# Transformer block with four attention variants, gated output and residual

A Trainium2 kernel in Tile, and a series of changes to it. Each change is traced through the code, then its result is given.

The kernel normalises a 512 × 1024 input, projects it with `w_in`, runs four attention groups of four heads each (`"s"` stick-breaking, `"f"` forgetting, `"m"` full with a relative bias, `"w"` sliding window), gates the heads and adds the `w_out` product to the input. Float32 operands are split into a float32r high part and a low part, so most products are three TensorE matmuls (`mm3`) accumulated in PSUM. ScalarE makes the high parts and the table functions, VectorE the low parts and reductions, GpSimd the weight low parts and masks, and loads go through `nc.sync`. Tiles come from pools in which tiles of one tag share `bufs` slots, and the framework derives the semaphores from the tile accesses. At the end `order_engines` simulates the traced instructions on the host and fixes each engine's order with `add_manual_dep` edges.

## The inputs

The reference program's inputs, by name, type and shape:

~~~text
x: float32 [1, 512, 1024]
norm_gain: float32 [1, 1024]
w_in: float32 [1, 1024, 3844]
b_forget: float32 [1, 4]
fox_qk_gain: float32 [1, 2, 64]
moba_qk_gain: float32 [1, 2, 64]
swa_qk_gain: float32 [1, 2, 64]
sinks: float32 [1, 4]
w_out: float32 [1, 1024, 1024]
rel_bias: float32 [32, 8]
~~~

## The kernel

This version passes the check below.

~~~python
from contextlib import ExitStack
import numpy as np
import concourse.bass as bass
import concourse.tile as tile
from concourse import mybir
from concourse.masks import make_identity
from concourse._compat import with_exitstack
F32 = mybir.dt.float32
F32R = mybir.dt.float32r
BF16 = mybir.dt.bfloat16
AF = mybir.ActivationFunctionType
ALU = mybir.AluOpType
AX = mybir.AxisListType
P = 128
T = 512
D = 1024
NT = T // P
NK = D // P
HD = 64
EPS = 1e-6
NEG = -1e30
LSIZE = 640
NRAW = 3
CUT = 2
XCUT = 2
XLO = lambda t, h: False
XSQ = lambda t, h: False
NPJ = 3
NSC = 2
NTP = 2
NW = 5
NV = 8
RATE = 6.0
POOLLO = lambda n: True
OUTU = 1.0
ORDER = "fqk fvf sg fg mqk mv mg wg wqkv"
NNAT = 4
WPRIO = 0
FQK, FVF, FG = 0, 512, 772
MQK, MV, MG = 1028, 1540, 1796
SQK, SV, SG = 2052, 2564, 2820
WQKV, WG = 3076, 3588
def _segoff(i):
    return sum(P * (NT - a) for a in range(i))
@with_exitstack
def block_kernel(ctx, tc, x, w_in, w_out, norm_gain, b_forget, fox_gain, moba_gain, swa_gain,
                 sinks, rel_ext, onehot, out):
    nc = tc.nc
    ctx.enter_context(nc.allow_non_contiguous_dma(reason="small vectors and bias bands"))
    slots = {}
    class Pool:
        def __init__(self, name, **kw):
            self.name = name
            self.pool = ctx.enter_context(tc.tile_pool(name=name, bufs=1, **kw))
        def tile(self, shape, dtype, tag, name, bufs=1):
            t = self.pool.tile(shape, dtype, tag=tag, name=name, bufs=bufs)
            slots[t.name] = (self.name + "." + tag, bufs, len(slots))
            return t
    pool = Pool
    cp = pool("const")
    wp = pool("w")
    sb = pool("sb")
    ps = pool("ps", space=bass.MemoryType.PSUM)
    dp = pool("dram", space=bass.MemoryType.DRAM)
    def pj(name):
        return ps.tile([P, 512], F32, tag="pj", name=name, bufs=NPJ)
    def sc(name):
        return ps.tile([P, 512], F32, tag="sc", name=name, bufs=NSC)
    def tp(name):
        return ps.tile([P, 512], F32, tag="tp", name=name, bufs=NTP)
    def pv(name):
        return ps.tile([P, 512], F32, tag="pv", name=name, bufs=1)
    def hi_copy(dst, src, scale=1.0):
        nc.scalar.activation(dst, src, AF.Copy if isinstance(scale, float) else AF.Identity,
                             scale=scale)
    def lo_part(dst, src, hi, scale=1.0):
        if isinstance(scale, float) and scale == 1.0:
            nc.vector.tensor_tensor(dst, src, hi.bitcast(F32), op=ALU.subtract)
        else:
            nc.vector.scalar_tensor_tensor(dst, src, scale, hi.bitcast(F32), op0=ALU.mult,
                                           op1=ALU.subtract)
    nc.scalar.preload_act_table_set("natural_log_exp_and_others")
    grow = cp.tile([NK, P], F32, tag="grow", name="grow")
    nc.sync.dma_start(grow, norm_gain.rearrange("a (k p) -> (a k) p", p=P))
    ident = cp.tile([P, P], F32, tag="ident", name="ident")
    make_identity(nc, ident)
    eps = cp.tile([P, 1], F32, tag="eps", name="eps")
    nc.vector.memset(eps, EPS)
    one = cp.tile([P, 1], F32, tag="one", name="one")
    nc.vector.memset(one, 1.0)
    class WSet:
        def __init__(self, name, c0, n):
            self.name, self.c0, self.n = name, c0, n
            self.kn = 2 if n > 300 else 4 if n == 256 else 3
            self.ks = [(k, min(k + self.kn, NK)) for k in range(0, NK, self.kn)]
            self.ch = {}
        def src(self, c):
            k0, k1 = self.ks[c]
            v = w_in[k0 * P:k1 * P, self.c0:self.c0 + self.n]
            return v.rearrange("(a p) n -> p a n", p=P), (k1 - k0, self.n)
        def get(self, k):
            c, kk = k // self.kn, k % self.kn
            return self.ch[c][0][:, kk, :], self.ch[c][1][:, kk, :]
    class OSet:
        name, ks = "o", [(k, k + 1) for k in range(NK)]
        ch = {}
        def src(self, c):
            r0 = erow[eorder[c][0]] + eorder[c][1] * P
            return w_out[r0:r0 + P, None, :].rearrange("p a n -> p a n"), (1, D)
    eorder = [("s", 0), ("s", 1), ("f", 0), ("f", 1), ("m", 0), ("m", 1), ("w", 0), ("w", 1)]
    erow = {"f": 0, "m": 256, "s": 512, "w": 768}
    oset = OSet()
    order = [WSet("sv", SV, 256), WSet("sqk", SQK, 512), WSet("fqk", FQK, 512),
             WSet("fvf", FVF, 260), WSet("mqk", MQK, 512), WSet("mv", MV, 256),
             WSet("sg", SG, 256), WSet("fg", FG, 256), WSet("mg", MG, 256),
             WSet("wg", WG, 256), WSet("wqkv", WQKV, 512), oset]
    byname = {o.name: o for o in order}
    order = [byname[n] for n in ("sv sqk " + ORDER + " o").split()]
    sets = {s.name: s for s in order}
    chunks = [(s, c) for s in order for c in range(len(s.ks))]
    raws = {}
    wstate = {"raw": 0, "split": 0}
    def load_raw():
        n = wstate["raw"]
        if n == len(chunks):
            return
        wstate["raw"] += 1
        s, c = chunks[n]
        src, (ka, nn) = s.src(c)
        raw = wp.tile([P, 1024], F32, tag="raw", name=f"raw_{s.name}{c}", bufs=NRAW)
        rv = raw[:, :ka * nn].rearrange("p (a b) -> p a b", b=nn)
        cut = CUT if n < 2 else 1
        for a0 in range(0, ka, ka // cut):
            nc.sync.dma_start(rv[:, a0:a0 + ka // cut], src[:, a0:a0 + ka // cut])
        raws[s.name, c] = rv
    def advance():
        n = wstate["split"]
        if n == len(chunks):
            return
        wstate["split"] += 1
        s, c = chunks[n]
        with tc.high_priority(offset=WPRIO if n >= NW else 0):
            while wstate["raw"] < min(n + NRAW, len(chunks)):
                load_raw()
            rv = raws.pop((s.name, c))
            nn = rv.shape[2]
            if s is oset and c >= NW:
                big = sb.tile([P, 2, D], F32R, tag="xh" if c < NW + 2 else "xl", name=f"wo{c}",
                              bufs=2)
                hi, lo = big[:, 0, :], big[:, 1, :]
            else:
                hi = wp.tile([P, 1024], F32R, tag="wh", name=f"wh_{s.name}{c}", bufs=NW)
                lo = wp.tile([P, 1024], F32R, tag="wl", name=f"wl_{s.name}{c}", bufs=NW)
            w = rv.shape[1] * nn
            hv = hi[:, :w].rearrange("p (a b) -> p a b", b=nn)
            lv = lo[:, :w].rearrange("p (a b) -> p a b", b=nn)
            ka = rv.shape[1]
            cut = CUT if n < 2 else 1
            for a0 in range(0, ka, ka // cut):
                a = slice(a0, a0 + ka // cut)
                hi_copy(hv[:, a], rv[:, a])
                if POOLLO(n):
                    nc.gpsimd.tensor_tensor(lv[:, a], rv[:, a], hv[:, a].bitcast(F32),
                                            op=ALU.subtract)
                else:
                    lo_part(lv[:, a], rv[:, a], hv[:, a])
            s.ch[c] = (hv, lv)
    xt = []
    for t in range(NT):
        xt.append([])
        for h in range(2):
            a = sb.tile([P, 512], F32, tag="gy", name=f"x{t}{h}", bufs=8)
            nc.sync.dma_start(a, x[t * P:(t + 1) * P, h * 512:(h + 1) * 512])
            xt[t].append(a)
            if t == 0:
                load_raw()
    while wstate["raw"] < NRAW:
        load_raw()
    gcol = cp.tile([P, NK], F32, tag="gcol", name="gcol")
    pt = tp("gT")
    nc.tensor.transpose(pt[:, :NK], grow, ident[:NK, :NK])
    nc.vector.tensor_copy(gcol, pt[:, :NK])
    def rsqrt(ms, scale, add, shape, name):
        r0 = cp.tile(shape, F32, tag="rs0" + str(shape[1]), name=f"r0{name}", bufs=2)
        m = cp.tile(shape, F32, tag="rsm" + str(shape[1]), name=f"rm{name}", bufs=2)
        u = cp.tile(shape, F32, tag="rsu" + str(shape[1]), name=f"ru{name}", bufs=2)
        nc.vector.tensor_scalar(m, ms, scale, add, op0=ALU.mult, op1=ALU.add)
        nc.scalar.activation(r0, m, AF.Ln)
        nc.scalar.activation(r0, r0, AF.Exp, scale=-0.5)
        nc.vector.scalar_tensor_tensor(u, r0, -0.5, r0, op0=ALU.mult, op1=ALU.mult)
        nc.vector.tensor_tensor(u, u, m, op=ALU.mult)
        return r0, u, m
    def newton(dst, r0, u):
        nc.vector.scalar_tensor_tensor(dst, u, 1.5, r0, op0=ALU.add, op1=ALU.mult)
    rx = cp.tile([P, NT], F32, tag="rx", name="rx")
    ex = cp.tile([P, NT], F32, tag="ex", name="ex")
    xh = [sb.tile([P, 4, T], F32R, tag="xh", name=f"xh{i}", bufs=2) for i in range(2)]
    xl = [sb.tile([P, 4, T], F32R, tag="xl", name=f"xl{i}", bufs=2) for i in range(2)]
    def x_norm(t):
        ms = cp.tile([P, 2], F32, tag="xms", name=f"xms{t}", bufs=2)
        for h in range(2):
            junk = sb.tile([P, 512], F32, tag="wk", name=f"xj{t}{h}", bufs=3)
            if XSQ(t, h):
                nc.vector.tensor_tensor_reduce(junk, xt[t][h], xt[t][h], scale=1.0, scalar=0.0,
                                               op0=ALU.mult, op1=ALU.add,
                                               accum_out=ms[:, h:h + 1])
            else:
                nc.scalar.activation(junk, xt[t][h], AF.Square, accum_out=ms[:, h:h + 1])
        nc.vector.tensor_tensor(ms[:, 0:1], ms[:, 0:1], ms[:, 1:2], op=ALU.add)
        r0, u, m = rsqrt(ms[:, 0:1], 1.0 / D, EPS, [P, 1], f"x{t}")
        newton(rx[:, t:t + 1], r0, u)
        nc.vector.tensor_scalar(ex[:, t:t + 1], m, EPS, None, op0=ALU.mult)
    for t in range(NT):
        for h in range(2):
            xs = xt[t][h]
            pt = tp(f"xT{t}{h}")
            for k in range(4):
                nc.tensor.transpose(pt[:, k * P:(k + 1) * P],
                                    xs[:, k * P:(k + 1) * P], ident)
            cut = XCUT if t == 0 else 1
            xg = sb.tile([P, 4, P], F32, tag="pm", name=f"xg{t}{h}", bufs=2)
            for k in range(0, 4, 4 // cut):
                ks = slice(k, k + 4 // cut)
                pk = pt.rearrange("p (k c) -> p k c", c=P)[:, ks]
                hv = xh[h][:, ks, t * P:(t + 1) * P]
                lv = xl[h][:, ks, t * P:(t + 1) * P]
                g = gcol[:, 4 * h:4 * h + 4][:, ks, None]
                nc.vector.tensor_tensor(xg[:, ks], pk, g.to_broadcast([P, 4 // cut, P]),
                                        op=ALU.mult)
                hi_copy(hv, xg[:, ks])
                if XLO(t, h):
                    nc.gpsimd.tensor_tensor(lv, xg[:, ks], hv.bitcast(F32), op=ALU.subtract)
                else:
                    lo_part(lv, xg[:, ks], hv)
            if t == 0:
                advance()
        if t > 0:
            advance()
        x_norm(t)
    while wstate["split"] < NW:
        advance()
    rrow = cp.tile([P, T], F32, tag="rrow", name="rrow")
    def r_row():
        pt = tp("rT")
        for t in range(NT):
            nc.tensor.matmul(pt[:, t * P:(t + 1) * P], rx[:, t:t + 1].to_broadcast([P, P]), ident,
                             start=True, stop=True)
        nc.vector.tensor_copy(rrow, pt)
    def X(k):
        return xh[k // 4][:, k % 4, :], xl[k // 4][:, k % 4, :]
    def col_gain(src, name, scale):
        g = cp.tile([P, 2], F32, tag=f"g{name}", name=f"g{name}")
        for h in range(2):
            nc.sync.dma_start(g[h * 64:(h + 1) * 64, :], src.rearrange("a d -> d a"))
        nc.gpsimd.tensor_scalar(g[:, 0:1], g[:, 0:1], scale, None, op0=ALU.mult)
        return g
    bf = cp.tile([P, 4], F32, tag="bf", name="bf")
    nc.sync.dma_start(bf, b_forget.to_broadcast([P, 4]))
    sk = cp.tile([P, 4], F32, tag="sk", name="sk")
    nc.sync.dma_start(sk, sinks.to_broadcast([P, 4]))
    nsk = cp.tile([P, 4], F32, tag="nsk", name="nsk")
    nc.gpsimd.tensor_scalar(nsk, sk, -1.0, None, op0=ALU.mult)
    gain = {"f": col_gain(fox_gain, "f", HD ** -0.5), "m": col_gain(moba_gain, "m", HD ** -0.5),
            "w": col_gain(swa_gain, "w", HD ** -0.5)}
    def mm3(dst, ah, al, bh, bl, first, last):
        nc.tensor.matmul(dst, ah, bh, start=first, stop=False)
        nc.tensor.matmul(dst, ah, bl, start=False, stop=False)
        nc.tensor.matmul(dst, al, bh, start=False, stop=last)
    def proj(name, step, nsteps, natural):
        s = sets[name]
        a = pj(f"p_{name}{step}")
        if natural:
            a = a[:, :s.n]
        c = slice(step * P, (step + 1) * P)
        for k in range(NK):
            h, l = X(k)
            wh, wl = s.get(k)
            if natural:
                mm3(a, h[:, c], l[:, c], wh, wl, k == 0, k == NK - 1)
            else:
                mm3(a, wh[:, c], wl[:, c], h, l, k == 0, k == NK - 1)
            if step == nsteps - 1 and k + 1 in [e for _, e in s.ks]:
                advance()
        return a
    def qk_nat(g, t, a, nkv):
        nat = sb.tile([P, 512], F32, tag="nat", name=f"nat_{g}{t}", bufs=NNAT)
        nh = 4 + nkv
        av = a[:, :nh * 64].rearrange("p (h d) -> p h d", d=HD)
        sq = sb.tile([P, nh, HD], F32, tag="wk", name=f"sq_{g}{t}", bufs=3)
        nc.scalar.activation(sq, av, AF.Square)
        ms = cp.tile([P, nh], F32, tag="qms", name=f"qms_{g}{t}", bufs=2)
        nc.vector.tensor_reduce(ms, sq, axis=AX.X, op=ALU.add)
        r, u, _ = rsqrt(ms, 1.0 / HD, ex[:, t:t + 1], [P, nh], f"{g}{t}")
        newton(r, r, u)
        if nkv == 4:
            nv = nat[:, :512].rearrange("p (h d) -> p h d", d=HD)
            nc.vector.tensor_tensor(nv, av, r[:, :, None].to_broadcast([P, 8, HD]), op=ALU.mult)
        else:
            qv = nat[:, 0:256].rearrange("p (h d) -> p h d", d=HD)
            kv = nat[:, 256:512].rearrange("p (h r d) -> p h r d", r=2, d=HD)
            nc.vector.tensor_tensor(qv, av[:, :4], r[:, 0:4, None].to_broadcast([P, 4, HD]),
                                    op=ALU.mult)
            nc.vector.tensor_tensor(kv, av[:, 4:, None, :].to_broadcast([P, nkv, 2, HD]),
                                    r[:, 4:, None, None].to_broadcast([P, nkv, 2, HD]),
                                    op=ALU.mult)
        return nat
    def v_split(g, j, a):
        vt = sb.tile([P, 512], F32R, tag="v", name=f"v_{g}{j}", bufs=NV)
        src = a.rearrange("p (h d) -> p h d", d=HD)
        o = vt[:, :2 * a.shape[1]].rearrange("p (h s d) -> p h s d", s=2, d=HD)
        r = rx[:, j:j + 1]
        hi_copy(o[:, :, 0, :], src, r)
        lo_part(o[:, :, 1, :], src, o[:, :, 0, :], r)
        return vt
    LO_, UP = slice(0, 64), slice(64, 128)
    def sl(s, rows):
        return s if isinstance(s, float) else s[rows]
    def q_pair(g, pr, pt):
        s = HD ** -0.5 if g == "s" else gain[g][:, 0:1]
        Q = []
        for h, (mine, other) in enumerate(((LO_, UP), (UP, LO_))):
            q = sb.tile([P, T], F32R, tag="qs", name=f"qs_{g}{pr}{h}", bufs=4)
            hi_copy(q[mine], pt[mine], sl(s, mine))
            lo_part(q[other], pt[mine], q[mine], sl(s, mine))
            Q.append(q)
        return Q
    def k_pair(g, pr, pt):
        s = 1.0 if g == "s" else gain[g][:, 1:2]
        kh = [sb.tile([P, T], F32R, tag="kh", name=f"kh_{g}{pr}{h}", bufs=4) for h in range(2)]
        kl = sb.tile([P, T], F32R, tag="kl", name=f"kl_{g}{pr}", bufs=2)
        hi_copy(kh[0], pt, s)
        lo_part(kl, pt, kh[0], s)
        hi_copy(kh[1][UP], pt[UP], sl(s, UP))
        hi_copy(kh[1][LO_], pt[UP], sl(s, UP))
        hi_copy(kh[0][UP], pt[LO_], sl(s, LO_))
        return [(kh[h], kl[r], r) for h, r in enumerate((LO_, UP))]
    def k_shared(g, kv, pt):
        s = gain[g][:, 1:2]
        kh = sb.tile([P, T], F32R, tag="kh", name=f"kh_{g}{kv}", bufs=4)
        kl = sb.tile([P, T], F32R, tag="kl", name=f"kl_{g}{kv}", bufs=2)
        hi_copy(kh, pt, s)
        lo_part(kl, pt, kh, s)
        return [(kh, kl[r], r) for r in (LO_, UP)]
    def qk_heads(g, src, nkv):
        if g == "s":
            return [(Q[h], K[h]) for Q, K in src for h in range(2)]
        res = []
        for pr in range(2):
            pt = []
            for c0, n in ((pr * P, "q"), (256 + pr * P, "k")):
                a = tp(f"{n}T_{g}{pr}")
                for t in range(NT):
                    nc.tensor.transpose(a[:, t * P:(t + 1) * P], src[t][:, c0:c0 + P], ident)
                pt.append(a)
            Q = q_pair(g, pr, pt[0])
            K = (k_pair if nkv == 4 else k_shared)(g, pr, pt[1])
            res += [(Q[h], K[h]) for h in range(2)]
        return res
    gates = {}
    ytile = {}
    def finish_head(g, h, pt_, V, vcol):
        acc = pv(f"o_{g}{h}")
        js = list(range(NT - 1, -1, -1))
        for n, j in enumerate(js):
            th, tl, (i0, i1) = pt_[j]
            lhs = V[j][:, vcol:vcol + 128]
            dst = acc[:, i0 * P:i1 * P]
            nc.tensor.matmul(dst, lhs, th, start=(n == 0), stop=False, skip_group_check=True)
            nc.tensor.matmul(dst, lhs, tl, start=False, stop=(n == len(js) - 1),
                             skip_group_check=True)
        return acc
    def out_half(g, h, acc):
        if h % 2 == 0:
            held[g, h // 2] = sb.tile([P, T], F32, tag="yh", name=f"oc_{g}{h // 2}", bufs=9)
        oc = held[g, h // 2]
        main, low = (slice(0, 64), slice(64, 128)) if h % 2 == 0 else (slice(64, 128),
                                                                       slice(0, 64))
        lc = sb.tile([P, T], F32, tag="lc", name=f"lc_{g}{h}", bufs=1)
        nc.scalar.activation(lc[main], acc[low], AF.Copy)
        nc.vector.tensor_tensor(oc[main], acc[main], lc[main], op=ALU.add)
    def pair_out(g, pr, oc):
        e = (g, pr)
        nc.gpsimd.tensor_tensor(oc, oc, gates[e], op=ALU.mult)
        yh = sb.tile([P, T], F32R, tag="yh", name=f"yh_{g}{pr}", bufs=9)
        yl = sb.tile([P, T], F32R, tag="gy", name=f"yl_{g}{pr}", bufs=8)
        hi_copy(yh, oc)
        lo_part(yl, oc, yh)
        ytile[e] = (yh, yl)
    def scores(g, h, i, n, Q, K):
        s = sc(f"s_{g}{h}{i}")[:, :n]
        c = slice(i * P, (i + 1) * P)
        kh, kl, r = K
        nc.tensor.matmul(s, Q[:, c], kh[:, i * P:i * P + n], start=True, stop=False)
        nc.tensor.matmul(s, Q[r, c], kl[:, i * P:i * P + n], start=False, stop=True)
        return s
    def pt_tiles(g, h, pm, blocks):
        res = {}
        for j in range(NT - 1, -1, -1):
            isee = [i for i in range(j + 1) if j - i < blocks[i][1]]
            n = len(isee) * P
            pt = tp(f"pT_{g}{h}{j}")[:, :n]
            for a, i in enumerate(isee):
                o = blocks[i][0] + (j - i) * P
                nc.tensor.transpose(pt[:, a * P:(a + 1) * P], pm[:, o:o + P], ident)
            th = sb.tile([P, n], F32R, tag=f"pth{j}", name=f"pth_{g}{h}{j}", bufs=1)
            tl = sb.tile([P, n], F32R, tag=f"ptl{j}", name=f"ptl_{g}{h}{j}", bufs=1)
            hi_copy(th, pt)
            lo_part(tl, pt, th)
            res[j] = (th, tl, (isee[0], isee[-1] + 1))
            yield res
    def softmax_head(g, h, Q, K, V, vcol, bias, nblk):
        pm = sb.tile([P, 1280], F32, tag="pm", name=f"pm_{g}{h}", bufs=2)
        off, blocks = 0, {}
        for i in range(NT):
            w = nblk(i)
            n = w * P
            blocks[i] = (off, w)
            s = scores(g, h, i, n, Q, K)
            seg = pm[:, off:off + n]
            nm = cp.tile([P, 1], F32, tag="nm", name=f"nm_{g}{h}{i}", bufs=4)
            sm = cp.tile([P, 1], F32, tag="sm", name=f"sm_{g}{h}{i}", bufs=4)
            init = nsk[:, h:h + 1] if g == "w" else 3.0e38
            nc.vector.tensor_tensor_reduce(seg, s, bias(i, n), scale=-1.0, scalar=init,
                                           op0=ALU.add, op1=ALU.min, accum_out=nm)
            nc.scalar.activation(seg, seg, AF.Exp, scale=-1.0, bias=nm, accum_out=sm)
            if g == "w":
                es = cp.tile([P, 1], F32, tag="es", name=f"es_{g}{h}{i}", bufs=2)
                nc.scalar.activation(es, sk[:, h:h + 1], AF.Exp, bias=nm)
                nc.vector.tensor_tensor(sm, sm, es, op=ALU.add)
            nc.vector.reciprocal(sm, sm)
            nc.vector.tensor_scalar(seg, seg, sm, None, op0=ALU.mult)
            off += n
            yield
        for res in pt_tiles(g, h, pm, blocks):
            yield
        out_half(g, h, finish_head(g, h, res, V, vcol))
        yield
    def sb_head(g, h, Q, K, V, vcol):
        pm = sb.tile([P, 1280], F32, tag="pm", name=f"pm_{g}{h}", bufs=2)
        blocks = {}
        for i in range(NT):
            n = (NT - i) * P
            off = _segoff(i)
            blocks[i] = (off, NT - i)
            z = scores(g, h, i, n, Q, K)
            seg = pm[:, off:off + n]
            l = sb.tile([P, T], F32, tag="wk", name=f"l_{h}{i}", bufs=3)[:, :n]
            nc.scalar.activation(l, z, AF.Abs)
            nc.scalar.activation(l, l, AF.Exp, scale=-1.0)
            nc.scalar.activation(l, l, AF.Ln, bias=one)
            nc.vector.scalar_tensor_tensor(l, z, 0.0, l, op0=ALU.max, op1=ALU.add)
            nc.gpsimd.affine_select(l[:, :P], l[:, :P], pattern=[[1, P]], base=-1,
                                    channel_multiplier=-1, compare_op=ALU.is_ge, fill=0.0)
            nc.vector.tensor_tensor_scan(seg, l, l, 0.0, ALU.add, ALU.bypass)
            nc.vector.tensor_tensor(seg, z, seg, op=ALU.subtract)
            nc.gpsimd.affine_select(seg[:, :P], seg[:, :P], pattern=[[1, P]], base=-1,
                                    channel_multiplier=-1, compare_op=ALU.is_ge, fill=NEG)
            nc.scalar.activation(seg, seg, AF.Exp)
            yield
        for res in pt_tiles(g, h, pm, blocks):
            yield
        out_half(g, h, finish_head(g, h, res, V, vcol))
        yield
    held = {}
    done_pairs = []
    def attention(g, nats, V, nkv):
        if g == "f":
            yield from fox_prep()
        for h, (Q, K) in enumerate(qk_heads(g, nats, nkv)):
            vcol = (h if nkv == 4 else h // 2) * 128
            if g == "s":
                yield from sb_head(g, h, Q, K, V, vcol)
            else:
                if g == "f":
                    fox_bias(h)
                    bias = lambda i, n, h=h: fxb[h, i][:, :n]
                    nblk = lambda i: NT - i
                elif g == "m":
                    load_band("m", h, T, "band", 2)
                    bias = lambda i, n, h=h: band["m", h][:, :n]
                    nblk = lambda i: NT - i
                else:
                    load_band("w", h, 256, "band", 2)
                    bias = lambda i, n, h=h: band["w", h][:, :n]
                    nblk = lambda i: min(2, NT - i)
                yield from softmax_head(g, h, Q, K, V, vcol, bias, nblk)
            if h % 2 == 1:
                if g == "w":
                    pair_out(g, h // 2, held[g, h // 2])
                else:
                    done_pairs.append((g, h // 2))
                yield
    fsp = cp.tile([P, NT, 4], F32, tag="fsp", name="fsp")
    scol = cp.tile([P, NT, 4], F32, tag="scol", name="scol")
    fxb = {}
    fbc = {}
    def fox_prep():
        v = cp.tile([P, NT, 4], F32, tag="fv", name="fv")
        nc.vector.tensor_tensor(v, fsp, bf[:, None, :].to_broadcast([P, NT, 4]), op=ALU.add)
        nc.vector.tensor_scalar(v, v, -1.0, None, op0=ALU.mult)
        l = cp.tile([P, NT, 4], F32, tag="fl", name="fl")
        nc.scalar.activation(l, v, AF.Abs)
        nc.scalar.activation(l, l, AF.Exp, scale=-1.0)
        nc.scalar.activation(l, l, AF.Ln, bias=one)
        nc.vector.scalar_tensor_tensor(v, v, 0.0, l, op0=ALU.max, op1=ALU.add)
        pt = tp("fT")
        for t in range(NT):
            nc.tensor.transpose(pt[:4, t * P:(t + 1) * P], v[:, t, :], ident)
        row = sb.tile([4, T], F32, tag="lc", name="frow")
        nc.vector.tensor_copy(row, pt[:4, :])
        S = sb.tile([4, T], F32, tag="fxb0", name="fS")
        nc.vector.memset(S[:, 0:1], 0.0)
        nc.vector.tensor_tensor_scan(S[:, 1:T], row[:, 0:T - 1], row[:, 0:T - 1], 0.0, ALU.add,
                                     ALU.bypass)
        sd = dp.tile([4, T], F32, tag="sd", name="sd")
        nc.sync.dma_start(sd, S)
        fbc["sd"] = sd
        pt = tp("fTc")
        for t in range(NT):
            nc.tensor.transpose(pt[:, t * 4:(t + 1) * 4], S[:, t * P:(t + 1) * P], ident[:4, :4])
        nc.vector.tensor_copy(scol, pt[:, :16].rearrange("p (t h) -> p t h", h=4))
        yield
    def fox_bias(h):
        bc = sb.tile([P, T], F32, tag="band", name=f"fbc{h}", bufs=2)
        nc.sync.dma_start(bc, fbc["sd"][h:h + 1, :].to_broadcast([P, T]))
        for i in range(NT):
            n = (NT - i) * P
            b = sb.tile([P, n], F32, tag=f"fxb{i}", name=f"fxb{h}{i}", bufs=1)
            nc.gpsimd.tensor_scalar(b, bc[:, i * P:], -1.0, scol[:, i, h:h + 1],
                                    op0=ALU.mult, op1=ALU.add)
            nc.gpsimd.affine_select(b[:, :P], b[:, :P], pattern=[[1, P]], base=0,
                                    channel_multiplier=-1, compare_op=ALU.is_ge, fill=NEG)
            fxb[h, i] = b
    band = {}
    rd = {"m": dp.tile([4, P, LSIZE], F32, tag="rdm", name="rdm"),
          "w": dp.tile([4, P, 384], F32, tag="rdw", name="rdw")}
    def rel_rows():
        re = cp.tile([34, 8], F32, tag="re", name="re")
        nc.sync.dma_start(re, rel_ext)
        oh = sb.tile([34, LSIZE], F32, tag="pm", name="oh", bufs=2)
        nc.sync.dma_start(oh, onehot)
        row = sb.tile([8, LSIZE], F32, tag="pm", name="relrow", bufs=2)
        for c0, c1 in ((0, 512), (512, LSIZE)):
            a = sc(f"rel{c0}")
            nc.tensor.matmul(a[:8, :c1 - c0], re, oh[:, c0:c1], start=True, stop=True)
            nc.vector.tensor_copy(row[:, c0:c1], a[:8, :c1 - c0])
        for h0, g, n in ((0, "m", LSIZE), (4, "w", 384)):
            nc.scalar.dma_start(rd[g], row[h0:h0 + 4, None, :n].to_broadcast([4, P, n]))
    def load_band(g, h, n, tag, bufs=1):
        b = sb.tile([P, n], F32, tag=tag, name=f"band_{g}{h}", bufs=bufs)
        ap = rd[g][:, :, :]
        w = rd[g].shape[2]
        nc.sync.dma_start(b, bass.AP(ap.tensor, ap.offset + h * P * w + 127,
                                     [[w - 1, P], [1, n]]))
        band[g, h] = b
    xres = {}
    def out_tile(t, half, ns, name):
        a = pj(f"{name}{t}{half}")
        c = slice(half * 512, (half + 1) * 512)
        r = slice(t * P, (t + 1) * P)
        for m, n in enumerate(ns):
            yh, yl = ytile[eorder[n]]
            wh, wl = (v[:, 0, :] for v in oset.ch[n])
            mm3(a, yh[:, r], yl[:, r], wh[:, c], wl[:, c], m == 0, m == len(ns) - 1)
        return a
    def qk_steps(g, name, nkv, nats):
        for t in range(NT):
            nats.append(qk_nat(g, t, proj(name, t, NT, True), nkv))
            yield
    def v_steps(g, name, V):
        for t in range(NT):
            a = proj(name, t, NT, True)
            if g == "f":
                nc.vector.tensor_scalar(fsp[:, t, :], a[:, 256:260], rx[:, t:t + 1], None,
                                        op0=ALU.mult)
            V.append(v_split(g, t, a[:, :256]))
            yield
    def gate_step(g, e):
        a = proj(g + "g", e, 2, False)
        gt = sb.tile([P, T], F32, tag="gy", name=f"gate_{g}{e}", bufs=8)
        nc.vector.tensor_tensor(gt, a, rrow, op=ALU.mult)
        gates[g, e] = gt
    def silu_all():
        with tc.high_priority(offset=100000):
            last = None
            for e in gates:
                i = nc.scalar.activation(gates[e], gates[e], AF.Silu)
                if last is not None:
                    after(i, last)
                last = i
            after(nc.scalar.preload_act_table_set("natural_log_exp_and_others"), last)
    def after(i, j):
        tc.add_manual_dep(getattr(i, "ins", i), getattr(j, "ins", j).name,
                          mybir.DependencyInfo(mybir.DependencyClass.NoSync,
                                               mybir.DependencyReason.DATA), reason="table")
    def weave(a, b, na, nb):
        done = 0
        for i in range(na):
            next(a, None)
            want = (i + 1) * nb // na
            while done < want:
                next(b, None)
                done += 1
        for _ in a:
            pass
        for _ in b:
            pass
    def chain(*its):
        for it in its:
            yield from it
    nats = {g: [] for g in "sfmw"}
    V = {g: [] for g in "sfmw"}
    spair = [[], []]
    for _ in v_steps("s", "sv", V["s"]):
        pass
    r_row()
    for e in range(4):
        p = proj("sqk", e, 4, False)
        a = sb.tile([P, T], F32, tag="wk", name=f"sqk{e}", bufs=3)
        nc.vector.tensor_tensor(a, p, rrow, op=ALU.mult)
        spair[e % 2].append((q_pair if e < 2 else k_pair)("s", e % 2, a))
    rel_rows()
    att = {"s": attention("s", spair, V["s"], 4), "f": attention("f", nats["f"], V["f"], 4),
           "m": attention("m", nats["m"], V["m"], 4), "w": attention("w", nats["w"], V["w"], 2)}
    state = {"credit": 0.0, "queue": ["s", "f", "m", "w"], "ready": {"s"}}
    def attend(units):
        state["credit"] += units * RATE
        while state["queue"] and state["queue"][0] in state["ready"] and state["credit"] >= 1:
            try:
                next(att[state["queue"][0]])
                state["credit"] -= 1
            except StopIteration:
                state["queue"].pop(0)
        state["credit"] = min(state["credit"], 1.0)
    def y_some():
        for e in eorder[:6]:
            if e in done_pairs and e not in ytile and state.get("silu"):
                pair_out(*e, held[e])
    def w_steps():
        for t in range(NT):
            a = proj("wqkv", t, NT, True)
            nats["w"].append(qk_nat("w", t, a, 2))
            V["w"].append(v_split("w", t, a[:, 384:512]))
            yield
    gs = {}
    for n in ORDER.split():
        if n[1:] == "g":
            for e in range(2):
                gate_step(n[0], e)
                attend(1.0)
            if len(gates) == 8:
                silu_all()
                state["silu"] = True
                y_some()
        else:
            g = n[0]
            st = {"qk": lambda: qk_steps(g, n, 4, nats[g]), "v": lambda: v_steps(g, n, V[g]),
                  "vf": lambda: v_steps(g, n, V[g]), "qkv": w_steps}[n[1:]]
            for _ in st():
                attend(1.0 if "qk" in n else 0.5)
                y_some()
            if "v" in n:
                state["ready"].add(g)
    while state["queue"][0] != "w":
        attend(1)
        y_some()
    while wstate["split"] < len(chunks):
        advance()
    for t in range(NT):
        xr = wp.tile([P, D], F32, tag="raw", name=f"xr{t}", bufs=NRAW)
        nc.sync.dma_start(xr, x[t * P:(t + 1) * P, :])
        for half in range(2):
            a = out_tile(t, half, range(6), "o1")
            c = slice(half * 512, (half + 1) * 512)
            if t < 2:
                if not xres:
                    big = sb.tile([P, 4, 512], F32, tag="xl", name="part", bufs=2)
                part = big[:, 2 * t + half, :]
            else:
                part = sb.tile([P, 512], F32, tag="nat", name=f"part{t}{half}", bufs=NNAT)
            nc.vector.tensor_tensor(part, a, xr[:, c], op=ALU.add)
            xres[t, half] = part
            attend(OUTU)
            y_some()
    while state["queue"]:
        attend(1)
    for t in range(NT):
        for half in range(2):
            a = out_tile(t, half, range(6, 8), "o2")
            c = slice(half * 512, (half + 1) * 512)
            o = xres[t, half]
            nc.vector.tensor_tensor(o, a, o, op=ALU.add)
            nc.sync.dma_start(out[t * P:(t + 1) * P, c], o)
    order_engines(tc, slots)
_LAT = {("Activation", "Activation"): 143, ("Activation", "DVE"): 145, ("Activation", "PE"): 217,
        ("Activation", "Pool"): 170, ("DVE", "Activation"): 128, ("DVE", "DVE"): 127,
        ("DVE", "PE"): 202, ("DVE", "Pool"): 155, ("PE", "Activation"): 197, ("PE", "DVE"): 196,
        ("PE", "PE"): 0, ("Pool", "Activation"): 80, ("Pool", "DVE"): 84, ("Pool", "Pool"): 88,
        ("Pool", "PE"): 150}
class _Access:
    def __init__(self, ap, slots):
        ten = ap.tensor
        dims = [tuple(d) for d in ap.ap]
        self.name = ten.name
        self.tag, self.bufs, self.born = slots.get(ten.name, ("dram", 0, 0))
        self.psum = self.tag.startswith("ps.")
        self.dram = self.tag.startswith("dram")
        self.parts = dims[0][1]
        self.cols = int(np.prod([c for _, c in dims[1:]]))
        if self.dram:
            self.p0, self.p1, self.runs = 0, 1, [(0, 1 << 40)]
        else:
            self.p0, f0 = divmod(ap.offset, int(np.prod(list(ten.shape)[1:])))
            self.p1 = self.p0 + self.parts
            steps = [d for d in dims[1:] if d[0]]
            n = steps.pop()[1] if steps and steps[-1][0] == 1 else 1
            at = [f0]
            for s, c in steps:
                at = [b + s * j for b in at for j in range(c)]
            self.runs = [(b, b + n) for b in at]
    def meets(self, o):
        return (self.p0 < o.p1 and o.p0 < self.p1
                and any(a < d and c < b for a, b in self.runs for c, d in o.runs))
class _Step:
    def __init__(self, k, ins, slots):
        self.k, self.ins = k, ins
        self.eng = str(ins.engine).split(".")[-1]
        self.kind = type(ins).__name__[4:]
        self.func = str(getattr(ins, "func", "")).split(".")[-1]
        get = lambda l: [_Access(a.bass_ap, slots) for a in l or ()
                         if getattr(a, "bass_ap", None) is not None]
        self.reads, self.writes = get(ins.ins), get(ins.outs)
        self.ends = set()
        self.starts = set()
        self.extra = 0
    def cost(self):
        n = self.writes[0].cols if self.writes else 1
        if self.eng == "PE":
            if "float32r" in str(self.ins.ins[0].dtype):
                return n / 2.4 + 2.5
            return (2 if any("ident" in a.name for a in self.reads) else 4) * n / 2.4 + 2.5
        if self.kind == "DMACopy":
            return 1040 if self.eng == "Pool" else 60
        if self.eng == "Activation":
            if self.kind == "LoadActFuncSet":
                return 1283
            return (n * 0.8333 + (51 if self.reads[0].psum else 94) + self.extra
                    + 93 * (len(self.reads) - 1) + 94 * (len(self.writes) - 1))
        if self.eng == "DVE":
            m = max([n] + [a.cols for a in self.reads])
            if self.kind == "Reciprocal":
                return 75
            if self.kind == "TensorScalarPtr":
                if len(self.reads) == 3:
                    return m * 1.0417 + 130
                if (m > 16 and len(self.reads) == 2 and self.reads[1].cols == 1
                        and not any(a.psum for a in self.reads)):
                    return m * 0.52 + 130
            return m * 1.0417 + 69
        if self.eng == "Pool":
            if self.kind == "TensorTensor":
                return n * 2.08 + 158
            if self.kind == "TensorScalarAffineSelect":
                return n * 0.83 + 138
            return n * 0.833 + (244 if len(self.reads) > 1 else 142)
        return 50
def _steps(nc, slots):
    steps = []
    for ins in nc.cur_f.blocks[-1].instructions:
        kind = type(ins).__name__
        if not kind.startswith("BassTile") and kind != "InstRegisterMove":
            steps.append(_Step(len(steps), ins, slots))
    seen, users = {}, {}
    for s in steps:
        both = [(False, a) for a in s.reads] + [(True, a) for a in s.writes]
        for wr, a in both:
            for o, owr, b in seen.get(a.name, ()):
                if a.psum and o.eng != s.eng or (wr or owr) and a.meets(b):
                    s.ends.add(o.k)
        for wr, a in both:
            seen.setdefault(a.name, []).append((s, wr, a))
            if a.bufs:
                users.setdefault((a.tag, a.born), []).append((s.k, a.bufs, a.psum))
    tags = {}
    for (tag, born), u in sorted(users.items()):
        tags.setdefault(tag, []).append(u)
        by = {}
        for k in sorted({k for k, _, _ in u}):
            by.setdefault(steps[k].eng, []).append(k)
        for l in by.values():
            for p, q in zip(l, l[1:]):
                steps[q if u[0][2] else l[-1]].starts.add(p)
    for us in tags.values():
        for p, q in zip(us, us[1:]):
            p, q = min(p)[0], min(q)[0]
            if p != q:
                steps[q].starts.add(p)
        bufs = us[0][0][1]
        for old, new in zip(us, us[bufs:]):
            olds = {k for k, _, _ in old}
            for k in {k for k, _, _ in new}:
                steps[k].ends |= olds - {k}
    silu = load = None
    plain = []
    for s in steps:
        if s.eng != "Activation":
            continue
        if s.kind == "LoadActFuncSet":
            if silu is not None:
                s.ends.add(silu.k)
            load, plain = s, []
        elif s.func == "Silu":
            if silu is None:
                s.extra = 1283
                s.ends |= set(plain)
            else:
                s.ends.add(silu.k)
            silu = s
        elif s.func in ("Exp", "Ln"):
            if load is not None:
                s.ends.add(load.k)
            plain.append(s.k)
    return steps
PRED = {}
def order_engines(tc, slots):
    steps = _steps(tc.nc, slots)
    after = [[] for _ in steps]
    behind = [[] for _ in steps]
    open_ = [0] * len(steps)
    ready = [0.0] * len(steps)
    for s in steps:
        for k in s.ends:
            after[k].append(s.k)
        s.starts -= s.ends
        for k in s.starts:
            behind[k].append(s.k)
        open_[s.k] = len(s.ends) + len(s.starts)
    free, can, queue = {}, {}, 0.0
    last = {}
    for s in steps:
        free[s.eng] = 0.0
        can.setdefault(s.eng, [])
        if not open_[s.k]:
            can[s.eng].append(s.k)
    info = mybir.DependencyInfo(mybir.DependencyClass.NoSync, mybir.DependencyReason.DATA)
    PRED.clear()
    for _ in steps:
        t, k = min((max(free[e], ready[k]), k) for e in can for k in can[e])
        s = steps[k]
        can[s.eng].remove(k)
        PRED[s.ins.name] = (t, t + s.cost())
        if s.eng in last:
            tc.add_manual_dep(s.ins, last[s.eng].ins.name, info, reason="order")
        last[s.eng] = s
        src, end = s.eng, t + s.cost()
        free[s.eng] = end
        if s.kind == "DMACopy":
            big = max(a.cols * a.parts for a in s.reads + s.writes)
            queue = max(t + (1400 if s.eng == "Pool" else 1550), queue) + big * 4 / 360.0
            src, end = "DMA", queue
        def release(ks, at, wait):
            for n in ks:
                e = steps[n].eng
                d = 0 if not wait else 900 if src == "DMA" else _LAT.get((src, e), 150)
                ready[n] = max(ready[n], at + d)
                open_[n] -= 1
                if not open_[n]:
                    can[e].append(n)
        release(after[k], end, True)
        release(behind[k], t, False)
def _onehot():
    bounds = list(range(17)) + [21, 27, 35, 46, 59, 77, 99, 128, 166, 216, 280, 363, 470]
    dist = np.arange(LSIZE) - 127
    bucket = np.searchsorted(np.array(bounds), np.clip(dist, 0, T - 1), side="right") - 1
    oh = np.zeros((34, LSIZE), np.float32)
    oh[bucket, np.arange(LSIZE)] = dist >= 0
    oh[32] = np.where(dist >= 0, 0.0, NEG)
    oh[33] = np.where((dist >= 0) & (dist < 128), 0.0, NEG)
    return oh
def kernel(**inputs):
    import concourse.bacc as bacc
    from concourse.bass_utils import run_bass_kernel_spmd as run
    f = lambda n: np.asarray(inputs[n], dtype=np.float32)
    pick = np.zeros((2, 8), np.float32)
    pick[0, :4] = 1.0
    pick[1, 4:] = 1.0
    arrays = {
        "x": np.ascontiguousarray(f("x")[0, ::-1]),
        "w_in": f("w_in")[0],
        "w_out": f("w_out")[0],
        "norm_gain": f("norm_gain"),
        "b_forget": f("b_forget"),
        "fox_gain": f("fox_qk_gain")[0],
        "moba_gain": f("moba_qk_gain")[0],
        "swa_gain": f("swa_qk_gain")[0],
        "sinks": f("sinks"),
        "rel_ext": np.concatenate([f("rel_bias"), pick]),
        "onehot": _onehot(),
    }
    arrays = {k: np.ascontiguousarray(v) for k, v in arrays.items()}
    nc = bacc.Bacc("TRN2", target_bir_lowering=False, num_devices=1)
    args = [nc.dram_tensor("in_" + k, v.shape, F32, kind="ExternalInput").ap()
            for k, v in arrays.items()]
    args.append(nc.dram_tensor("out_0", (T, D), F32, kind="ExternalOutput").ap())
    with tile.TileContext(nc) as tc:
        block_kernel(tc, *args)
    r = run(nc, [{"in_" + k: v for k, v in arrays.items()}], core_ids=[0])
    return np.ascontiguousarray(r.results[0]["out_0"][::-1])[None]
~~~

## The check

Each version is built for the chip and then run in the instruction-level simulator with its race detector on. The run must end, and the outputs must be finite and agree with the reference within bounds. A version can fail by a data race (a PSUM bank conflict among them), a semaphore race, a deadlock, NaN or inf, wrong values, a read of memory that it has not written, or a refusal by the build. The simulator fills memory that was never written with NaN and refuses most reads of bytes that still belong to an earlier tile. Tile gives a tile its slot at its first write; tiles of one tag take their slots in the order in which the code first writes them, while other ready work may be reordered; a deadlock over slots is found when the kernel is built.

## Change 1, to the kernel above

This one passes the check and is taken as given; a later change starts from it.

~~~diff
--- before.py
+++ after.py
@@ -821,7 +821,6 @@
                 s.ends.add(load.k)
             plain.append(s.k)
     return steps
-PRED = {}
 def order_engines(tc, slots):
     steps = _steps(tc.nc, slots)
     after = [[] for _ in steps]
@@ -835,20 +834,18 @@
         for k in s.starts:
             behind[k].append(s.k)
         open_[s.k] = len(s.ends) + len(s.starts)
-    free, can, queue = {}, {}, 0.0
+    free, can, queue, rings = {}, {}, 0.0, []
     last = {}
     for s in steps:
-        free[s.eng] = 0.0
+        free[s.eng] = 600.0
         can.setdefault(s.eng, [])
         if not open_[s.k]:
             can[s.eng].append(s.k)
     info = mybir.DependencyInfo(mybir.DependencyClass.NoSync, mybir.DependencyReason.DATA)
-    PRED.clear()
     for _ in steps:
         t, k = min((max(free[e], ready[k]), k) for e in can for k in can[e])
         s = steps[k]
         can[s.eng].remove(k)
-        PRED[s.ins.name] = (t, t + s.cost())
         if s.eng in last:
             tc.add_manual_dep(s.ins, last[s.eng].ins.name, info, reason="order")
         last[s.eng] = s
~~~

## Change 2, to the kernel above

~~~diff
--- before.py
+++ after.py
@@ -789,7 +789,10 @@
             by.setdefault(steps[k].eng, []).append(k)
         for l in by.values():
             for p, q in zip(l, l[1:]):
-                steps[q if u[0][2] else l[-1]].starts.add(p)
+                if u[0][2]:
+                    steps[q].ends.add(p)
+                else:
+                    steps[l[-1]].ends.add(p)
     for us in tags.values():
         for p, q in zip(us, us[1:]):
             p, q = min(p)[0], min(q)[0]
@@ -821,7 +824,6 @@
                 s.ends.add(load.k)
             plain.append(s.k)
     return steps
-PRED = {}
 def order_engines(tc, slots):
     steps = _steps(tc.nc, slots)
     after = [[] for _ in steps]
@@ -843,12 +845,10 @@
         if not open_[s.k]:
             can[s.eng].append(s.k)
     info = mybir.DependencyInfo(mybir.DependencyClass.NoSync, mybir.DependencyReason.DATA)
-    PRED.clear()
     for _ in steps:
         t, k = min((max(free[e], ready[k]), k) for e in can for k in can[e])
         s = steps[k]
         can[s.eng].remove(k)
-        PRED[s.ins.name] = (t, t + s.cost())
         if s.eng in last:
             tc.add_manual_dep(s.ins, last[s.eng].ins.name, info, reason="order")
         last[s.eng] = s
~~~

The change makes same-engine accesses to one tile wait in `_steps` for the earlier access's end rather than its start, and deletes `PRED`. Two things are to be checked: whether the `ends` and `starts` edges stay free of cycles so that `order_engines` always finds a ready step, and whether the resulting engine order agrees with the order in which tiles of each tag are first written.

For each engine `l` holds the sorted step indices that touch one tile. In PSUM each `q` now gets its predecessor `p` in `ends`; elsewhere `l[-1]` gets every earlier `p`. These are the same pairs that `starts` received before, and in each `p` has the lower index. `order_engines` does `s.starts -= s.ends` before it sets `open_`, so a pair present in both sets is counted once and released once. The before-relations are therefore unchanged, no cycle can appear, and `can` is not empty while steps remain. Only the release moves, from `t` to `end` plus a latency (a `_LAT` entry, or 900 after a DMA).

First accesses of a tag are still chained by `steps[q].starts.add(p)` over `us`, and `steps[k].ends |= olds - {k}` still puts all users of the old tile ahead of the new one. Later ready times may reorder steps that are ready together, but both relations bind whichever is picked. First writes thus keep creation order, each with a slot already given up. The added edges are `NoSync`, so data waits stay with the framework's own tracking. No line that reads `PRED` remains.

Verdict: it passes the check.

Result: the version passed the check.

## Change 3, on top of change 1

~~~diff
--- before.py
+++ after.py
@@ -43,8 +43,7 @@
 def _segoff(i):
     return sum(P * (NT - a) for a in range(i))
 @with_exitstack
-def block_kernel(ctx, tc, x, w_in, w_out, norm_gain, b_forget, fox_gain, moba_gain, swa_gain,
-                 sinks, rel_ext, onehot, out):
+def block_kernel(ctx, tc, x, w_in, w_out, small, rel_ext, onehot, out):
     nc = tc.nc
     ctx.enter_context(nc.allow_non_contiguous_dma(reason="small vectors and bias bands"))
     slots = {}
@@ -80,8 +79,10 @@
             nc.vector.scalar_tensor_tensor(dst, src, scale, hi.bitcast(F32), op0=ALU.mult,
                                            op1=ALU.subtract)
     nc.scalar.preload_act_table_set("natural_log_exp_and_others")
-    grow = cp.tile([NK, P], F32, tag="grow", name="grow")
-    nc.sync.dma_start(grow, norm_gain.rearrange("a (k p) -> (a k) p", p=P))
+    sm_in = cp.tile([P, 22], F32, tag="small", name="small")
+    nc.sync.dma_start(sm_in, small)
+    gcol, bf, sk = sm_in[:, 0:8], sm_in[:, 8:12], sm_in[:, 12:16]
+    gain = {g: sm_in[:, 16 + 2 * i:18 + 2 * i] for i, g in enumerate("fmw")}
     ident = cp.tile([P, P], F32, tag="ident", name="ident")
     make_identity(nc, ident)
     eps = cp.tile([P, 1], F32, tag="eps", name="eps")
@@ -176,10 +177,6 @@
                 load_raw()
     while wstate["raw"] < NRAW:
         load_raw()
-    gcol = cp.tile([P, NK], F32, tag="gcol", name="gcol")
-    pt = tp("gT")
-    nc.tensor.transpose(pt[:, :NK], grow, ident[:NK, :NK])
-    nc.vector.tensor_copy(gcol, pt[:, :NK])
     def rsqrt(ms, scale, add, shape, name):
         r0 = cp.tile(shape, F32, tag="rs0" + str(shape[1]), name=f"r0{name}", bufs=2)
         m = cp.tile(shape, F32, tag="rsm" + str(shape[1]), name=f"rm{name}", bufs=2)
@@ -248,20 +245,8 @@
         nc.vector.tensor_copy(rrow, pt)
     def X(k):
         return xh[k // 4][:, k % 4, :], xl[k // 4][:, k % 4, :]
-    def col_gain(src, name, scale):
-        g = cp.tile([P, 2], F32, tag=f"g{name}", name=f"g{name}")
-        for h in range(2):
-            nc.sync.dma_start(g[h * 64:(h + 1) * 64, :], src.rearrange("a d -> d a"))
-        nc.gpsimd.tensor_scalar(g[:, 0:1], g[:, 0:1], scale, None, op0=ALU.mult)
-        return g
-    bf = cp.tile([P, 4], F32, tag="bf", name="bf")
-    nc.sync.dma_start(bf, b_forget.to_broadcast([P, 4]))
-    sk = cp.tile([P, 4], F32, tag="sk", name="sk")
-    nc.sync.dma_start(sk, sinks.to_broadcast([P, 4]))
     nsk = cp.tile([P, 4], F32, tag="nsk", name="nsk")
     nc.gpsimd.tensor_scalar(nsk, sk, -1.0, None, op0=ALU.mult)
-    gain = {"f": col_gain(fox_gain, "f", HD ** -0.5), "m": col_gain(moba_gain, "m", HD ** -0.5),
-            "w": col_gain(swa_gain, "w", HD ** -0.5)}
     def mm3(dst, ah, al, bh, bl, first, last):
         nc.tensor.matmul(dst, ah, bh, start=first, stop=False)
         nc.tensor.matmul(dst, ah, bl, start=False, stop=False)
@@ -464,6 +449,9 @@
     held = {}
     done_pairs = []
     def attention(g, nats, V, nkv):
+        if g != "s":
+            nc.gpsimd.tensor_scalar(gain[g][:, 0:1], gain[g][:, 0:1], HD ** -0.5, None,
+                                    op0=ALU.mult)
         if g == "f":
             yield from fox_prep()
         for h, (Q, K) in enumerate(qk_heads(g, nats, nkv)):
@@ -821,6 +809,7 @@
                 s.ends.add(load.k)
             plain.append(s.k)
     return steps
+PRED = {}
 def order_engines(tc, slots):
     steps = _steps(tc.nc, slots)
     after = [[] for _ in steps]
@@ -842,6 +831,7 @@
         if not open_[s.k]:
             can[s.eng].append(s.k)
     info = mybir.DependencyInfo(mybir.DependencyClass.NoSync, mybir.DependencyReason.DATA)
+    PRED.clear()
     for _ in steps:
         t, k = min((max(free[e], ready[k]), k) for e in can for k in can[e])
         s = steps[k]
@@ -853,7 +843,14 @@
         free[s.eng] = end
         if s.kind == "DMACopy":
             big = max(a.cols * a.parts for a in s.reads + s.writes)
-            queue = max(t + (1400 if s.eng == "Pool" else 1550), queue) + big * 4 / 360.0
+            if s.eng == "Pool":
+                queue = max(t + 1400, queue) + big * 4 / 360.0
+            else:
+                if len(rings) > 7:
+                    t = max(t, rings[-8] + 620)
+                free[s.eng] = t + 475
+                queue = max(t + 1130, queue) + big * 4 / 360.0
+                rings.append(queue)
             src, end = "DMA", queue
         def release(ks, at, wait):
             for n in ks:
@@ -885,12 +882,11 @@
         "x": np.ascontiguousarray(f("x")[0, ::-1]),
         "w_in": f("w_in")[0],
         "w_out": f("w_out")[0],
-        "norm_gain": f("norm_gain"),
-        "b_forget": f("b_forget"),
-        "fox_gain": f("fox_qk_gain")[0],
-        "moba_gain": f("moba_qk_gain")[0],
-        "swa_gain": f("swa_qk_gain")[0],
-        "sinks": f("sinks"),
+        "small": np.concatenate(
+            [f("norm_gain")[0].reshape(NK, P).T, np.tile(f("b_forget"), (P, 1)),
+             np.tile(f("sinks"), (P, 1))]
+            + [np.tile(f(g)[0].T, (2, 1)) for g in ("fox_qk_gain", "moba_qk_gain",
+                                                     "swa_qk_gain")], axis=1),
         "rel_ext": np.concatenate([f("rel_bias"), pick]),
         "onehot": _onehot(),
     }
~~~

The change packs the small vectors into one host array loaded as `small`, scales `gain` in place inside `attention`, and models DMA issue with `rings`. Two things are to be checked: whether the 22 columns hold the values that `gcol`, `bf`, `sk` and `gain` slice out, and whether each query gain is scaled exactly once before `q_pair` reads it.

The host array joins 8 + 4 + 4 + 2 + 2 + 2 = 22 columns. `f("norm_gain")[0].reshape(NK, P).T` puts gain `k * 128 + p` at row `p`, column `k`, which is what the transpose of `grow` gave `gcol`. `b_forget` and `sinks` are tiled down 128 rows into columns 8:12 and 12:16. Each qk gain is transposed to 64 × 2 and stacked twice, as the two DMAs in `col_gain` did, in the order fox, moba, swa, matching `16 + 2 * i` over `"fmw"`. The dictionary order `x, w_in, w_out, small, rel_ext, onehot` is that of the signature, so every slice holds its value.

`col_gain` and its multiply are gone. The new `nc.gpsimd.tensor_scalar` stands at the head of `attention`, whose body runs once for each of f, m and w. It is traced before `qk_heads` calls `q_pair`, on the same column of `sm_in`, so the framework orders the DMA, the multiply and the reads. Each query column carries one factor 0.125, and the key column stays as loaded.

`rings` moves only `t`, `free` and `queue`; the `open_` test that admits a step is unchanged.

Verdict: it passes the check.

Result: the version passed the check.

## Change 4, on top of change 3

~~~diff
--- before.py
+++ after.py
@@ -1,4 +1,4 @@
-from contextlib import ExitStack
+from contextlib import ExitStack, contextmanager
 import numpy as np
 import concourse.bass as bass
 import concourse.tile as tile
@@ -22,6 +22,9 @@
 LSIZE = 640
 NRAW = 3
 CUT = 2
+WARM = 0
+SLACK = 0
+XN = 0
 XCUT = 2
 XLO = lambda t, h: False
 XSQ = lambda t, h: False
@@ -46,7 +49,14 @@
 def block_kernel(ctx, tc, x, w_in, w_out, small, rel_ext, onehot, out):
     nc = tc.nc
     ctx.enter_context(nc.allow_non_contiguous_dma(reason="small vectors and bias bands"))
-    slots = {}
+    slots, moved = {}, {}
+    @contextmanager
+    def later(n):
+        ins = nc.cur_f.blocks[-1].instructions
+        n0 = len(ins)
+        yield
+        for i in list(ins)[n0:]:
+            moved[i.name] = n
     class Pool:
         def __init__(self, name, **kw):
             self.name = name
@@ -83,6 +93,12 @@
     nc.sync.dma_start(sm_in, small)
     gcol, bf, sk = sm_in[:, 0:8], sm_in[:, 8:12], sm_in[:, 12:16]
     gain = {g: sm_in[:, 16 + 2 * i:18 + 2 * i] for i, g in enumerate("fmw")}
+    if WARM:
+        zero = cp.tile([P, P], F32, tag="zero", name="zero")
+        nc.vector.memset(zero, 0.0)
+        pt = tp("warm")
+        for i in range(WARM):
+            nc.tensor.matmul(pt[:, :P], zero, zero, start=True, stop=True)
     ident = cp.tile([P, P], F32, tag="ident", name="ident")
     make_identity(nc, ident)
     eps = cp.tile([P, 1], F32, tag="eps", name="eps")
@@ -679,7 +695,7 @@
             o = xres[t, half]
             nc.vector.tensor_tensor(o, a, o, op=ALU.add)
             nc.sync.dma_start(out[t * P:(t + 1) * P, c], o)
-    order_engines(tc, slots)
+    order_engines(tc, slots, moved)
 _LAT = {("Activation", "Activation"): 143, ("Activation", "DVE"): 145, ("Activation", "PE"): 217,
         ("Activation", "Pool"): 170, ("DVE", "Activation"): 128, ("DVE", "DVE"): 127,
         ("DVE", "PE"): 202, ("DVE", "Pool"): 155, ("PE", "Activation"): 197, ("PE", "DVE"): 196,
@@ -810,7 +826,7 @@
             plain.append(s.k)
     return steps
 PRED = {}
-def order_engines(tc, slots):
+def order_engines(tc, slots, moved):
     steps = _steps(tc.nc, slots)
     after = [[] for _ in steps]
     behind = [[] for _ in steps]
@@ -832,10 +848,14 @@
             can[s.eng].append(s.k)
     info = mybir.DependencyInfo(mybir.DependencyClass.NoSync, mybir.DependencyReason.DATA)
     PRED.clear()
+    prio = [s.k + moved.get(s.ins.name, 0) for s in steps]
     for _ in steps:
-        t, k = min((max(free[e], ready[k]), k) for e in can for k in can[e])
+        t, e = min((max(free[e], ready[k]), e) for e in can for k in can[e])
+        _, k, t = min((prio[k], k, max(free[e], ready[k])) for k in can[e]
+                      if max(free[e], ready[k]) <= t + SLACK)
         s = steps[k]
         can[s.eng].remove(k)
+        PRED[s.ins.name] = (t, t + s.cost())
         if s.eng in last:
             tc.add_manual_dep(s.ins, last[s.eng].ins.name, info, reason="order")
         last[s.eng] = s
~~~

The change adds `WARM`, `SLACK`, `XN`, `later` and `moved`, fills `PRED`, and makes `order_engines` choose an engine first and then a step by `prio`. Two things are to be checked: whether the engine order under the new tie-breaking still lets every tile get its slot without a deadlock, and whether `t`, `e` and `k` after the second `min` describe one step that is ready on that engine.

`_steps` is unchanged, and `can[e]` receives a step only when its `open_` count over `ends` and `starts` is 0. Formerly a tie in `t` between engines went to the lowest `k`; now it goes to the lowest engine name. That can change what is picked when several engines start together, as all do at 600.0. It cannot pick a step ahead of one it depends on. The slot edges `steps[k].ends |= olds - {k}` and the first-access chain in `starts` therefore hold in the new order, and no first write precedes the release of its slot.

The first `min` returns the earliest `t` and an engine `e` that owns a step starting then. The second looks only at `can[e]` with `SLACK` at 0, so its filter keeps the steps starting exactly at `t`, at least one. It returns `prio[k]`, `k` and that step's own start, so `k` belongs to `e` and `can[s.eng].remove(k)` finds it. `later` is never entered, so `moved` is empty and `prio[k]` equals `k`. `WARM` is 0, which skips its block, and `PRED` is stored but never read back.

Verdict: it passes the check.

Result: the version passed the check.

## Change 5, on top of change 2

~~~diff
--- before.py
+++ after.py
@@ -464,6 +464,9 @@
     held = {}
     done_pairs = []
     def attention(g, nats, V, nkv):
+        if g != "s":
+            nc.gpsimd.tensor_scalar(gain[g][:, 0:1], gain[g][:, 0:1], HD ** -0.5, None,
+                                    op0=ALU.mult)
         if g == "f":
             yield from fox_prep()
         for h, (Q, K) in enumerate(qk_heads(g, nats, nkv)):
~~~

The change adds a `nc.gpsimd.tensor_scalar` at the start of `attention` that multiplies the first column of `gain[g]` by `HD ** -0.5` for every group but `"s"`. Two things are to be checked: whether that in-place write is ordered before the reads of `gain[g]` in `q_pair`, and whether the column has been multiplied by `HD ** -0.5` exactly once when `q_pair` reads it.

The new multiply runs on GpSimd when the `attention` generator of a group is first advanced. It is traced before `qk_heads`, which calls `q_pair`, and it writes the bytes that `hi_copy` and `lo_part` then read through `s = ... gain[g][:, 0:1]`. The framework tracks that write and those reads on the tile, so they see the new value. The ordering holds.

The column reaches `attention` already scaled. `gain` is built by `col_gain(fox_gain, "f", HD ** -0.5)` and its two siblings, and each call ends in `nc.gpsimd.tensor_scalar(g[:, 0:1], g[:, 0:1], scale, ...)`. With `HD` at 64 the first multiply gives a factor 0.125 and the second makes it 0.015625. `q_pair` applies that to the high and low query parts alike, while `k_pair` and `k_shared` read column 1, which is unscaled.

The scores of groups f, m and w are thus one eighth of what they should be, while the bias in `tensor_tensor_reduce` and the sinks keep full size. Only `"s"`, which uses the float `HD ** -0.5`, is unaffected. Twelve of sixteen heads form finite but wrong softmax weights, and the output is wrong.

Verdict: it gives wrong values.

Result: the version gave wrong values.

~~~text
output 0 (1, 512, 1024): relative error 5.053e-01 (under 2e-2 is asked for); farthest at (0, 408, 141): -34.332496643066406 for 71.41168212890625
~~~

## Change 6, on top of change 2

~~~diff
--- before.py
+++ after.py
@@ -22,9 +22,6 @@
 LSIZE = 640
 NRAW = 3
 CUT = 2
-XCUT = 2
-XLO = lambda t, h: False
-XSQ = lambda t, h: False
 NPJ = 3
 NSC = 2
 NTP = 2
@@ -200,12 +197,7 @@
         ms = cp.tile([P, 2], F32, tag="xms", name=f"xms{t}", bufs=2)
         for h in range(2):
             junk = sb.tile([P, 512], F32, tag="wk", name=f"xj{t}{h}", bufs=3)
-            if XSQ(t, h):
-                nc.vector.tensor_tensor_reduce(junk, xt[t][h], xt[t][h], scale=1.0, scalar=0.0,
-                                               op0=ALU.mult, op1=ALU.add,
-                                               accum_out=ms[:, h:h + 1])
-            else:
-                nc.scalar.activation(junk, xt[t][h], AF.Square, accum_out=ms[:, h:h + 1])
+            nc.scalar.activation(junk, xt[t][h], AF.Square, accum_out=ms[:, h:h + 1])
         nc.vector.tensor_tensor(ms[:, 0:1], ms[:, 0:1], ms[:, 1:2], op=ALU.add)
         r0, u, m = rsqrt(ms[:, 0:1], 1.0 / D, EPS, [P, 1], f"x{t}")
         newton(rx[:, t:t + 1], r0, u)
@@ -217,25 +209,14 @@
             for k in range(4):
                 nc.tensor.transpose(pt[:, k * P:(k + 1) * P],
                                     xs[:, k * P:(k + 1) * P], ident)
-            cut = XCUT if t == 0 else 1
-            xg = sb.tile([P, 4, P], F32, tag="pm", name=f"xg{t}{h}", bufs=2)
-            for k in range(0, 4, 4 // cut):
-                ks = slice(k, k + 4 // cut)
-                pk = pt.rearrange("p (k c) -> p k c", c=P)[:, ks]
-                hv = xh[h][:, ks, t * P:(t + 1) * P]
-                lv = xl[h][:, ks, t * P:(t + 1) * P]
-                g = gcol[:, 4 * h:4 * h + 4][:, ks, None]
-                nc.vector.tensor_tensor(xg[:, ks], pk, g.to_broadcast([P, 4 // cut, P]),
-                                        op=ALU.mult)
-                hi_copy(hv, xg[:, ks])
-                if XLO(t, h):
-                    nc.gpsimd.tensor_tensor(lv, xg[:, ks], hv.bitcast(F32), op=ALU.subtract)
-                else:
-                    lo_part(lv, xg[:, ks], hv)
+            for k in range(4):
+                pk = pt[:, k * P:(k + 1) * P]
+                hv = xh[h][:, k, t * P:(t + 1) * P]
+                g = gcol[:, 4 * h + k:4 * h + k + 1]
+                hi_copy(hv, pk, g)
+                lo_part(xl[h][:, k, t * P:(t + 1) * P], pk, hv, g)
             if t == 0:
                 advance()
-        if t > 0:
-            advance()
         x_norm(t)
     while wstate["split"] < NW:
         advance()
@@ -467,7 +448,10 @@
         if g == "f":
             yield from fox_prep()
         for h, (Q, K) in enumerate(qk_heads(g, nats, nkv)):
-            vcol = (h if nkv == 4 else h // 2) * 128
+            if nkv == 4:
+                vcol = h * 128
+            else:
+                vcol = (h // 2) * 192 + (h % 2) * 64
             if g == "s":
                 yield from sb_head(g, h, Q, K, V, vcol)
             else:
@@ -608,6 +592,7 @@
     def chain(*its):
         for it in its:
             yield from it
+    rel_rows()
     nats = {g: [] for g in "sfmw"}
     V = {g: [] for g in "sfmw"}
     spair = [[], []]
@@ -619,7 +604,6 @@
         a = sb.tile([P, T], F32, tag="wk", name=f"sqk{e}", bufs=3)
         nc.vector.tensor_tensor(a, p, rrow, op=ALU.mult)
         spair[e % 2].append((q_pair if e < 2 else k_pair)("s", e % 2, a))
-    rel_rows()
     att = {"s": attention("s", spair, V["s"], 4), "f": attention("f", nats["f"], V["f"], 4),
            "m": attention("m", nats["m"], V["m"], 4), "w": attention("w", nats["w"], V["w"], 2)}
     state = {"credit": 0.0, "queue": ["s", "f", "m", "w"], "ready": {"s"}}
~~~

The change splits `xh` and `xl` straight from PSUM per `k`, removes `xg` and one `advance`, calls `rel_rows` earlier, and computes `vcol` differently when `nkv` is 2. Two things are to be checked: whether `V[j][:, vcol:vcol + 128]` covers exactly the hi and lo columns `v_split` wrote for that head, and whether `xh` plus `xl` still equals the transposed input times `gcol`.

For `"w"`, `v_split` gets `a[:, 384:512]`, two heads of 64, and writes `vt[:, :256]`: head 0 high in 0:64 and low in 64:128, head 1 high in 128:192 and low in 192:256. The new `vcol` for h = 0 to 3 is 0, 64, 192, 256. Head 1 reads 64:192, a low part beside another head's high part; that is a second fault, but those bytes are written, so nothing stops there.

Head 2 reads 192:320. `js` starts at 3, so its first matmul takes `V[3]`, the last `"w"` tile, whose columns 256:320 nobody wrote. Tag `v` has 8 slots for 16 tiles, so this slot held an earlier tile that `v_split` filled to column 512. Those bytes still belong to it, and the read is refused. A chip would multiply stale values.

`xh` and `xl` hold: `hi_copy` scales `pk` by the column `g`, as the Trainium skill's "ScalarE: Activation LUTs" states for an ACTIVATE, and `lo_part` forms `pk * g` minus that high part. The break is the `vcol` slice in `finish_head`.

Verdict: it reads memory that it has not written, or goes out of bounds.

Result: the version read memory that it had not written, or went out of bounds.

~~~text
RuntimeError: Attempt to read data for sbuf tensor v_w3_3035 (id: 546) accessed memory that's potentially conflicting with
  - v_f0_1128 (line 53, id: 186)
~~~
